# A change to a kernel

A Trainium2 kernel in Tile. Each change is traced through the code before it is run; then its result is given, and at the end why.

## The inputs

From the reference program:

~~~python
D_MODEL = 1024
BATCH = 1
SEQ = 1024
DEPTH = 2
N_MIXERS = 2
N_ATTN_LAYERS = (DEPTH + 1) // 2
N_HGRN_LAYERS = DEPTH // 2
ATTN_HEAD_DIM = 64
ATTN_HEADS = D_MODEL // ATTN_HEAD_DIM
DILATED_PATTERNS = ((128, 1), (512, 4), (2048, 16))
N_GROUPS = len(DILATED_PATTERNS)
ROPE_THETA = 10000.0
HGRN_EXPAND = 128
HGRN_HEADS = D_MODEL // HGRN_EXPAND
HGRN_DK = HGRN_EXPAND
HGRN_DV = D_MODEL // HGRN_HEADS
HGRN_CHUNK = 64
D_FF = 4 * D_MODEL
LN_EPS = 1e-5
RMS_EPS = 1e-6
DEEPNORM_ALPHA = (2 * DEPTH) ** 0.25
DEEPNORM_BETA = (8 * DEPTH) ** -0.25
kernel_name = 'hybrid_dilated_attn_hgrn2_deepnorm'
F32 = jnp.float32
_drawn_inputs = setup_inputs
def setup_inputs(seed: int = 0) -> dict:
    key = jax.random.key(seed)
    ks = jax.random.split(key, 13)
    d_attn_in = N_GROUPS * 3 * ATTN_HEADS * ATTN_HEAD_DIM
    d_attn_out = ATTN_HEADS * ATTN_HEAD_DIM
    d_hgrn_in = 2 * HGRN_HEADS * HGRN_DK + HGRN_HEADS * HGRN_DV
    d_hgrn_out = HGRN_HEADS * HGRN_DV
    nrm = lambda k, shape, scale: jax.random.normal(k, shape, F32) * scale
    return {
        'x': nrm(ks[0], (BATCH, SEQ, D_MODEL), 1.0),
        'attn_w_in': nrm(ks[1], (N_ATTN_LAYERS, D_MODEL, d_attn_in), D_MODEL ** -0.5),
        'attn_w_out': nrm(ks[2], (N_ATTN_LAYERS, d_attn_out, D_MODEL), d_attn_out ** -0.5 * DEEPNORM_BETA),
        'hgrn_w_in': nrm(ks[3], (N_HGRN_LAYERS, D_MODEL, d_hgrn_in), D_MODEL ** -0.5),
        'hgrn_w_out': nrm(ks[4], (N_HGRN_LAYERS, d_hgrn_out, D_MODEL), d_hgrn_out ** -0.5 * DEEPNORM_BETA),
        'hgrn_norm_g': 1.0 + nrm(ks[5], (N_HGRN_LAYERS, d_hgrn_out), 0.02),
        'lb_logits': nrm(ks[6], (DEPTH, HGRN_HEADS * HGRN_DK), 0.1),
        'ln_mix_g': 1.0 + nrm(ks[7], (DEPTH, D_MODEL), 0.02),
        'ln_mix_b': nrm(ks[8], (DEPTH, D_MODEL), 0.02),
        'ln_ffn_g': 1.0 + nrm(ks[9], (DEPTH, D_MODEL), 0.02),
        'ln_ffn_b': nrm(ks[10], (DEPTH, D_MODEL), 0.02),
        'ffn_w_up': nrm(ks[11], (DEPTH, D_MODEL, D_FF), D_MODEL ** -0.5),
        'ffn_w_down': nrm(ks[12], (DEPTH, D_FF, D_MODEL), D_FF ** -0.5 * DEEPNORM_BETA),
    }
def setup_inputs(seed=0):
    import zlib
    import numpy as np
    out = dict(_drawn_inputs(seed))
    spreads = {}
    factors = {'hgrn_norm_g': 60.239, 'lb_logits': 8.0}
    for name, (base, spread) in spreads.items():
        noise = np.random.default_rng([zlib.crc32(name.encode()), seed]).standard_normal(out[name].shape)
        drawn = base * np.exp(spread * noise) if base else spread * noise
        out[name] = __import__('jax').numpy.asarray(drawn.astype(out[name].dtype))
    for name, factor in factors.items():
        out[name] = (out[name] * factor).astype(out[name].dtype)
    return out
~~~

## The kernel

This version passes the check below. Parts that the changes do not touch are left out, as marked.

~~~python
import math
from contextlib import ExitStack
import concourse.bass as bass
import concourse.tile as tile
from concourse import mybir
from concourse.masks import make_identity
from concourse._compat import with_exitstack
F32 = mybir.dt.float32
F32R = mybir.dt.float32r
U8 = mybir.dt.uint8
AF = mybir.ActivationFunctionType
ALU = mybir.AluOpType
AX = mybir.AxisListType
P = 128
D = 1024
S = 1024
NK = D // P
# ... lines 18 to 20 left out
GORD = (2, 1, 0)
NG = 3
FF = 4096
NFF = FF // P
ALPHA = 4 ** 0.25
LN_EPS = 1e-5
# ... lines 27 to 35 stand in the diff
NAHEAD = 8
NSTAY = 4
LATE = 2
LOADUP = 6
SPLITUP = 3
HOLD = 5
# ... lines 42 to 45 left out
LOADW = 8
SPLITW = 5
UNIT0 = 3
KEEP = {9: 2, 11: 3, 13: 4, 15: 5, 18: 6}
RESIDENT = 2
MIX = ((20, 21, 21, 24, 25, 30, 31, 32, 33, 33, 34, 35, 35, 36),
# ... lines 52 to 58 stand in the diff
    ctx: ExitStack,
    tc: tile.TileContext,
    x: bass.AP,
    xT: bass.AP,
    w_attn: bass.AP,
    w_attn_out: bass.AP,
# ... lines 65 to 76 left out
    masks: bass.AP,
    cmask: bass.AP,
    smask: bass.AP,
    bsel: bass.AP,
    out: bass.AP,
):
# ... lines 83 to 89 stand in the diff
    def U(name, dt=F32):
        return up.tile([P, 1024], dt, name=name, tag="u")
    def bank(tag, name):
        return ps.tile([P, 512], F32, name=name, tag=tag, bufs={"mm": 3, "s": 2, "pt": 2, "o": 1}[tag])
    def small(shape, name, bufs=4, dt=F32):
        return sp.tile(shape, dt, name=name, tag=name, bufs=bufs)
    act = nc.scalar.activation
    class in_order:
        def __init__(self, engines):
            self.engines = engines
        def __enter__(self):
            self.first = len(nc.cur_bb.bb.instructions)
        def __exit__(self, *_):
            before = {}
            for i in list(nc.cur_bb.bb.instructions)[self.first:]:
                if i.engine in self.engines:
                    if i.engine in before:
                        tc.add_manual_dep(i, before[i.engine], mybir.DependencyInfo(
                            mybir.DependencyClass.NoSync, mybir.DependencyReason.DATA), reason="in_order")
                    before[i.engine] = i.name
# ... lines 110 to 118 left out
    def split(raw, hi, lo):
        act(hi, raw, AF.Copy)
        nc.vector.tensor_sub(lo, raw, hi.bitcast(F32))
    def w_load(ap, name):
        raw = U(name + "r")
        nc.sync.dma_start(raw, ap)
        hi = U(name + "h", F32R)
        lo = U(name + "l", F32R)
        split(raw, hi, lo)
        return hi, lo
    class XT:
        def __init__(self, name):
            self.hi = [U(name + "h", F32R) for _ in range(NK // 2)]
            self.lo = [U(name + "l", F32R) for _ in range(NK // 2)]
        def h(self, k, c=slice(0, 512)):
            return self.hi[k // 2][:, (k % 2) * 512 + c.start:(k % 2) * 512 + c.stop]
        def l(self, k, c=slice(0, 512)):
            return self.lo[k // 2][:, (k % 2) * 512 + c.start:(k % 2) * 512 + c.stop]
    def new_xT(half, name):
        return XT(name)
    def proj(w, xs):
        wh = w[0].rearrange("p (k c) -> p k c", c=P)
        wl = w[1].rearrange("p (k c) -> p k c", c=P)
        o = bank("mm", "pmm")
        for k in range(NK):
            nc.tensor.matmul(o, wh[:, k], xs.h(k), start=k == 0, stop=False)
            nc.tensor.matmul(o, wh[:, k], xs.l(k), start=False, stop=False)
            nc.tensor.matmul(o, wl[:, k], xs.h(k), start=False, stop=k == NK - 1)
        return o
    def rows(ps_t, a, w, t, dm, ks, start, stop):
        n = len(ks)
        for i, k in enumerate(ks):
            ah, al = a[k]
            wh, wl = w[k][:2]
            c = slice(dm * 512, dm * 512 + 512)
# ... lines 154 to 160 left out
    def ln_math(z, gB, bB, store=None):
        st = small([P, 2, 6], "lnst")
        for i in range(2):
            nc.vector.bn_stats(st[:, i], z[:, i * 512:(i + 1) * 512])
        mv = small([P, 2], "lnmv")
        nc.vector.bn_aggr(mv, st)
# ... lines 167 to 174 left out
        if store is not None:
            for i in range(2):
                c = slice(i * 512, i * 512 + 512)
# ... lines 178 to 182 left out
    def z_tr(z):
        out_ = []
        for j in range(2):
            pt = bank("pt", "lnpt")
# ... lines 187 to 189 left out
            out_.append(pt)
        return out_
    def put(his, los, src, c, eng=None):
        src = src.rearrange("p (k c) -> p k c", c=P)
        for i in range(2):
            hi = his[i].rearrange("p (k c) -> p k c", c=512)[:, :, c]
            lo = los[i].rearrange("p (k c) -> p k c", c=512)[:, :, c]
            act(hi, src[:, 2 * i:2 * i + 2], AF.Copy)
            (eng or nc.vector).tensor_sub(lo, src[:, 2 * i:2 * i + 2], hi.bitcast(F32))
    def ln_tr(t, z, xs):
        x_ = xs[t // 4]
        c = slice((t % 4) * P, (t % 4) * P + P)
        for j, pt in enumerate(z_tr(z)):
            put(x_.hi[2 * j:2 * j + 2], x_.lo[2 * j:2 * j + 2], pt, c)
    class Fast:
# ... lines 205 to 215 left out
        def keep(self, n, t):
# ... lines 217 to 219 left out
        def add(self, t, z):
            half, c = t // 4, slice((t % 4) * P, (t % 4) * P + P)
            first = not self.seen or self.seen[0] == half
            self.seen.append(half)
            v, g = nc.vector, nc.gpsimd
            p0, p1 = z_tr(z)
            def scratch(n):
                return wp.tile([P, 512], F32, name=f"fs{n}", tag="p" if n % 2 else "pts")
# ... lines 228 to 234 left out
            if first:
                a, b = ("11", "21") if half == 0 else ("12", "22")
                act(self.keep(a, t), p0, AF.Copy)
                act(self.keep(b, t), p1, AF.Copy)
                return
            t1, t2, t3, t4 = (scratch(n) for n in (1, 2, 3, 4))
            if half == 1:
# ... lines 242 to 244 left out
                g.tensor_sub(t1, w12, self.keep("11", t))
# ... lines 246 to 248 left out
                g.tensor_sub(t4, self.keep("21", t), t2)
            else:
                b22 = self.keep("22", t)
                v.tensor_sub(t1, self.keep("12", t), p0)
                g.tensor_sub(t3, b22, self.keep("12", t))
# ... lines 254 to 259 left out
    def parts_of(src, name):
        t = U(name, F32R)
        split(src, t[:, 0:512], t[:, 512:1024])
        return t
    def attention(pre, hc):
# ... lines 265 to 267 left out
        groups = [units[i:i + 2] for i in range(0, len(units), 2)]
# ... lines 269 to 271 left out
        pairs = [[(block(u, 1), block(u, 0)) for u in us] + [(block(us[0], 2), block(us[1], 2))] for us in groups]
        ORDA = (2, 1, 6, 7, 4, 5, 3)
        seq = [(gi, i, j) for gi in range(len(groups)) for i in ORDA for j in range(3)]
        L, R = slice(0, 512), slice(512, 1024)
        xtd = dp.tile([7, 2, P, 2048], F32, name="xtd")
        opT, xr, xc = {}, {}, {}
        def load_x(b, q, cs=(slice(0, 1024),)):
            half, k0 = int(b[1]) - 1, (int(b[0]) - 1) * 2048 + q * 1024
            xr.setdefault(b, []).append(U("x" + b))
# ... lines 281 to 286 left out
        def make_T(i):
# ... lines 288 to 296 left out
            src = xc.pop(src) if src == "T3" or src == "T4" else xc[src] if src in xc else xr[src]
            hi = [U("xh", F32R) for _ in range(2)]
            lo = [U("xl", F32R) for _ in range(2)]
            for q in range(2):
                if i == 2:
                    for c in (L, R):
                        split(src[q][:, c], hi[q][:, c], lo[q][:, c])
                else:
                    split(src[q], hi[q], lo[q])
            return hi, lo
        def keep_T(m):
            for n, part in enumerate(opT[m]):
                for q in range(2):
                    nc.sync.dma_start(xtd[ORDA[m] - 1, n][:, q * 1024:(q + 1) * 1024], part[q].bitcast(F32))
        def get_T(m, n):
            if m >= 7 * len(groups):
# ... lines 313 to 326 left out
        raw, H = {}, {}
        def load_w(n):
            if n >= len(seq):
                return
            gi, i, j = seq[n]
            for half in {1: (0,), 2: (0,), 6: (0, 1), 7: (0, 1), 3: (0, 1), 5: (1,), 4: (1,)}[i]:
                if (gi, j, half) not in raw:
                    raw[gi, j, half] = U("w" + "ab"[half])
                    nc.sync.dma_start(raw[gi, j, half], w_attn[pairs[gi][j][half]])
# ... lines 336 to 340 left out
        def split_w_(n):
            if n >= len(seq):
                return
            gi, i, j = seq[n]
            v = nc.vector
            a = [raw[gi, j, half][:, c] if (gi, j, half) in raw else None for half in (0, 1) for c in (L, R)]
            if i == 6:
                t = U("wc")
                s1, s2 = comb[gi, j] = t[:, L], t[:, R]
# ... lines 350 to 353 left out
            elif i == 4:
                s2 = comb[gi, j][1]
                v.tensor_sub(s2, raw[gi, j, 0][:, R], s2)
            src = a[{2: 1, 1: 0, 7: 2, 4: 3}[i]] if i in (2, 1, 7, 4) else comb[gi, j][0 if i == 5 else 1]
# ... lines 358 to 361 left out
        def low_w(n):
            if n in lows:
                v = nc.vector
                v.tensor_sub(H[n][:, R], lows.pop(n), H[n][:, L].bitcast(F32))
# ... lines 366 to 373 left out
        def constants2():
            selw = wp.tile([P, 512], F32, name="selw", tag="p")[:, :NG * P]
# ... lines 376 to 384 left out
        def rope(e, g, nm):
            rot = U("rot")
            for b4 in range(4):
                o = (b4 ^ 1) * 32
                nc.sync.dma_start(rot[b4 * 32:b4 * 32 + 32, :], e[o:o + 32, :])
            qT = U(nm)
# ... lines 391 to 397 stand in the diff
            def vtrans():
                vn = U("vn")
                for j in range(2):
                    pt = bank("pt", "vpt")
                    for i in range(4):
                        b = j * 4 + i
                        nc.tensor.transpose(pt[:, i * P:(i + 1) * P], vT[:, b * P:(b + 1) * P], ident)
                    act(vn[:, j * 512:(j + 1) * 512], pt, AF.Copy)
                st["vn"] = vn
            def qk(b0):
                sb = [bank("s", "s").rearrange("p (b k) -> p b k", b=2) for _ in range(2)]
                for j in range(2):
                    b = b0 + j
                    prev = has_prev(b)
                    n = 256 if prev else 128
                    k0 = (b - 1 if prev else b) * P
                    for h in range(2):
                        nc.tensor.matmul(sb[h][:, j, :n], qT[h * HD:(h + 1) * HD, b * P:(b + 1) * P],
                                         kT[h * HD:(h + 1) * HD, k0:k0 + n], start=True, stop=True,
                                         skip_group_check=True)
                for j in range(2):
                    b = b0 + j
                    prev = has_prev(b)
                    n = 256 if prev else 128
                    m = mask[:, 0:256] if prev else (mask[:, 256:384] if g == 2 else mask[:, 128:256])
                    p = wp.tile([P, 2, 256], F32, name="p", tag="p")
                    for h in range(2):
                        nm = sS[:, 0, h, b:b + 1]
                        nc.vector.tensor_tensor_reduce(p[:, h, :n], sb[h][:, j, :n], m, -0.125, 3.0e38,
                                                       op0=ALU.add, op1=ALU.min, accum_out=nm)
                    for h in range(2):
                        act(p[:, h, :n], p[:, h, :n], AF.Exp, bias=sS[:, 0, h, b:b + 1], scale=-1.0,
                            accum_out=sS[:, 1, h, b:b + 1])
                    st["p", b] = p
            def ptr(b):
                p = st.pop(("p", b))
                nb = 2 if has_prev(b) else 1
                pt = bank("pt", "ppt")
                for h in range(2):
                    for i in range(nb):
                        nc.tensor.transpose(pt[:, (h * nb + i) * P:(h * nb + i + 1) * P],
                                            p[:, h, i * P:(i + 1) * P], ident)
                pts = wp.tile([P, 512], F32, name="pts", tag="pts")
                act(pts[:, :2 * nb * P], pt[:, :2 * nb * P], AF.Copy)
                st["pt", b] = pts
            def pv(b):
                if b % 4 == 0:
                    st["o"] = bank("o", "o")
                o = st["o"]
                pts = st.pop(("pt", b))
                nb = 2 if has_prev(b) else 1
                for i in range(nb):
                    kb = b - nb + 1 + i
                    for h in range(2):
                        nc.tensor.matmul(o[h * HD:(h + 1) * HD, (b % 4) * P:(b % 4 + 1) * P],
                                         st["vn"][:, kb * P + h * HD:kb * P + (h + 1) * HD],
                                         pts[:, (h * nb + i) * P:(h * nb + i + 1) * P],
                                         start=i == 0, stop=i == nb - 1, skip_group_check=True)
                if b % 4 == 3:
                    hb = b // 4
                    d = DIL[g]
                    if d == 1:
                        act(og[:, hb * 512:(hb + 1) * 512], o, AF.Copy)
                    else:
# ... lines 462 to 467 stand in the diff
                [lambda: pv(0), lambda: pv(1), lambda: qk(4), lambda: ptr(2), lambda: ptr(3)],
                [lambda: pv(2), lambda: pv(3), lambda: qk(6), lambda: ptr(4), lambda: ptr(5)],
                [lambda: pv(4), lambda: pv(5), lambda: ptr(6), lambda: ptr(7)],
                [lambda: pv(6), lambda: pv(7)],
            ]
        def combine_tr(pr, g, sS, ml):
            pt = bank("pt", "mpt")
            nc.tensor.transpose(pt[:32, 0:P], sS.rearrange("p w a b -> p (w a b)"), ident)
            sr = small([32, P], "sr", 2)
            act(sr, pt[:32, 0:P], AF.Copy)
            yield
            md = mdram[pr, g]
            nc.sync.dma_start(md.rearrange("w h (b q) -> (w h b) q", q=P), sr)
            yield
# ... lines 482 to 490 left out
            yield
        def combine(pr, ml):
# ... lines 493 to 504 left out
            yield
# ... lines 506 to 509 left out
            yield
# ... lines 511 to 513 left out
            fh = wp.tile([P, 512], F32R, name="fh", tag="p")[:16, :NG * P].rearrange("p (g t) -> p g t", t=P)
            fl = wp.tile([P, 512], F32R, name="fl", tag="pts")[:16, :NG * P].rearrange("p (g t) -> p g t", t=P)
            act(fh, l, AF.Copy)
            yield
            v.tensor_sub(fl, l, fh.bitcast(F32))
            yield
            for g in range(NG):
                for i, f in enumerate((fh, fl)):
# ... lines 522 to 524 left out
            yield
        def combine_mul(pr, og, hb):
            c = slice(hb * 512, hb * 512 + 512)
            acc = og[0]
            for g in GORD:
                fb = bank("pt", "fb")
                nc.tensor.matmul(fb, sel[:, g * P:(g + 1) * P], frow[:, c], start=True, stop=True)
                nc.vector.tensor_mul(og[g][:, c], og[g][:, c], fb)
                yield
            nc.vector.tensor_add(og[2][:, c], og[2][:, c], og[1][:, c])
            nc.vector.tensor_add(acc[:, c], acc[:, c], og[2][:, c])
            yield
            if hb:
                if pr < SPILL[0]:
                    nc.sync.dma_start(ond[0, pr], acc)
                    oN.append(ond[0, pr])
                else:
                    oN.append(acc)
            yield
        oN = []
        fill = {}
        def at(slot, f):
            fill.setdefault(slot, []).append(f)
        ep, acc, part = {}, {}, {}
        ml, ogs = {}, {}
# ... lines 550 to 554 left out
        def product(n):
            gi, i, j = seq[n]
            begin, end = i in (2, 1, 5), i in (2, 4, 3)
            if begin:
                acc[j] = bank("mm", "pmm")
            o, w = acc[j], H.pop(n)
            hi, lo = opT[n // 3]
            for k in range(4):
                wh, wl = w[:, k * P:(k + 1) * P], w[:, 512 + k * P:512 + (k + 1) * P]
                c = slice(k % 2 * 512, k % 2 * 512 + 512)
                nc.tensor.matmul(o, wh, hi[k // 2][:, c], start=begin and k == 0, stop=False, skip_group_check=True)
                nc.tensor.matmul(o, wh, lo[k // 2][:, c], start=False, stop=False, skip_group_check=True)
                nc.tensor.matmul(o, wl, hi[k // 2][:, c], start=False, stop=end and k == 3, skip_group_check=True)
            v = nc.vector
            if i == 2:
                ep[gi, j, 0] = U("vT" if j == 2 else "e")
                if j == 2:
                    part[0] = U("vp")
            if i == 6:
                ep[gi, j, 1] = U("vT" if j == 2 else "e")
            dx, dy = (DIL[u[1]] for u in groups[gi]) if j == 2 else (1, 1)
            ex, ey = ep[gi, j, 0], ep.get((gi, j, 1))
# ... lines 577 to 600 left out
        res = {}
        tail = []
        def unit_work(gi, a, base):
            pr, g = groups[gi][a]
            if pr not in ml:
                ml[pr] = small([16, 2, NG, P], "ml", 1)
                ogs[pr] = [None] * NG
            sS = small([P, 2, 2, 8], "stats", 3)
            adds = {}
            def rope_of(t):
# ... lines 611 to 617 stand in the diff
            work = []
            later = [lambda: [f() for f in work.pop(0)] for _ in range(5)]
            trs = combine_tr(pr, g, sS, ml[pr])
            stats = [lambda: next(trs, None)] * 3
            mix = []
            if g == GORD[-1]:
                steps = combine(pr, ml[pr])
                mix = [lambda: next(steps, None)] * 5
                for hb in range(2):
                    muls = combine_mul(pr, ogs[pr], hb)
                    mix += [lambda muls=muls: next(muls, None)] * (4 + hb)
# ... lines 629 to 634 stand in the diff
        for c in (R, L):
            for j in range(3):
                if (c, j) != (R, 0):
                    first_w(j, c)
            if c == R:
# ... lines 640 to 645 left out
        for n in range(LOADW):
            load_w(n)
        for n in range(SPLITW):
            split_w_(n)
            if n <= SPLITW - 2:
# ... lines 651 to 656 stand in the diff
            if j == 1 and n // 3 >= 5:
                get_T(n // 3 + 2, 0)
            if j == 2 and n // 3 >= 5:
                get_T(n // 3 + 2, 1)
            if n == 11:
                constants()
            if n == 30:
# ... lines 664 to 672 stand in the diff
            if n in KEEP:
                keep_T(KEEP[n])
            product(n)
            for f in fill.pop(n, []):
                f()
            low_w(n + SPLITW - 2)
            split_w_(n + SPLITW)
            if n % 21 == 14:
                last = gi == len(groups) - 1
                base = n + 7
                work = [unit_work(gi, a, base) for a in range(2)]
                for a in range(2):
                    adds, rope_of, core, stats, mix = work[a]
                    steps = [f for t in range(2) for f in (lambda rope_of=rope_of, t=t: rope_of(t),
                                                           lambda adds=adds, t=t: adds[t][0](),
                                                           lambda adds=adds, t=t: adds[t][1]())]
                    if last:
                        both = [lambda f=f: (f[0](), f[1]()) for f in (steps[1:3], steps[4:6])]
                        tail.append(([steps[0], both[0], steps[3], both[1]], core, stats, mix))
                        continue
                    for k, f in zip(ROPES[a], steps):
                        at(base + k, f)
                    for k, f in enumerate(core):
# ... lines 696 to 717 stand in the diff
            self.w, self.raw, self.xo = {}, {}, [None, None]
        def load_w(self, k):
            raw = U("wor")
# ... lines 721 to 741 stand in the diff
            nc.sync.dma_start(raw[:, c], self.w_dram[k][:, c])
            split(raw[:, c], hi[:, c], lo[:, c])
            if dm == 1:
                self.w[k] = (hi, lo)
        def load(self, k, oN, h):
            if k >= SPILL[self.mixer]:
                self.raw[k] = oN[k]
                return
            self.raw[k] = U("onr")
            c = slice(h * 512, h * 512 + 512)
            nc.sync.dma_start(self.raw[k][:, c], oN[k][:, c])
        def split_k(self, k, h):
            if self.xo[h] is None:
                self.xo[h] = new_xT(h, self.name + "o")
            split(self.raw[k][:, h * 512:(h + 1) * 512], self.xo[h].h(k), self.xo[h].l(k))
        def pre(self, oN):
            for k in range(NPRE):
                self.load(k, oN, 0)
# ... lines 760 to 766 stand in the diff
        name = pr.name
        split_k = pr.split_k
        for k in range(NK):
# ... lines 770 to 781 stand in the diff
                zt = U("z")
                nc.sync.dma_start(zt, resid(len(z)))
                z.append(zt)
        load_z(2)
        parts = {}
        total = max(len(fill), 1)
# ... lines 788 to 793 stand in the diff
                    f()
                count[1] += 1
        def stage_a(tiles, ks):
            os = [bank("mm", "pmm") for _ in tiles]
            for k in ks:
                for (t, dm), o in zip(tiles, os):
                    rows(o, a, w, t, dm, (k,), k == ks[0], k == ks[-1])
                    tick()
            for (t, dm), o in zip(tiles, os):
                c = slice(dm * 512, dm * 512 + 512)
                nc.vector.scalar_tensor_tensor(z[t][:, c], z[t][:, c], ALPHA, o, op0=ALU.mult, op1=ALU.add)
                parts[t, dm] = ks
        ahead = [k for k in range(NK)]
        def second(n):
            for _ in range(n):
                if ahead and len(oN) > ahead[0]:
# ... lines 810 to 818 stand in the diff
                pr.load_w(k)
                pr.split_w(k, 1)
            k = len(ks)
            if k < 7 and len(oN) > k and k < len(w):
                pr.raw[k] = oN[k]
                split_k(k, 0)
                ks = ks + [k]
            stage_a([(t, dm)], ks)
            if n >= EARLY[pr.mixer]:
                second(2)
        while len(w) < NK:
            k = len(w)
            pr.load_w(k)
            pr.split_w(k, 1)
# ... lines 833 to 844 stand in the diff
        def fin(t, dms=(0, 1)):
            load_z(t)
            for dm in dms:
                o = bank("mm", "pmm")
                c = slice(dm * 512, dm * 512 + 512)
                old = parts.get((t, dm), [])
                rows(o, a, w, t, dm, [k for k in range(NK) if k not in old], True, True)
                if old:
                    nc.vector.tensor_add(z[t][:, c], o, z[t][:, c])
                else:
                    nc.vector.scalar_tensor_tensor(z[t][:, c], z[t][:, c], ALPHA, o, op0=ALU.mult, op1=ALU.add)
            if 1 in dms:
# ... lines 857 to 870 stand in the diff
        tr(3)
        fin(6, (1,))
        fin(7)
        late = []
        for t in (4, 5, 6, 7):
            late += [None] * LATE + [lambda t=t: tr(t)]
        return xn, late
    def ffn(li, xf, late, res, gB_ap, bB_ap, last, pre=None):
# ... lines 879 to 881 left out
        NP = NFF // 2
        v, g = nc.vector, nc.gpsimd
        L, R = slice(0, 512), slice(512, 1024)
        seq = [(p, i) for p in range(NAHEAD) for i in (1, 2)]
        seq += [(p, i) for p in range(NAHEAD) for i in (6, 5, 7, 4, 3)]
        seq += [(p, i) for p in range(NAHEAD, NP) for i in (1, 6, 2, 7, 5, 4, 3)]
        raw, comb, H = {}, {}, {}
        st = [{} for _ in range(NP)]
        def key(p, half, i):
            return p, half, p < NAHEAD and i < 3
        def load_up(n):
            if n >= len(seq):
                return
            p, i = seq[n]
            if i == 6 and NSTAY <= p < NAHEAD:
                t = st[p]["a"] = U("upa")
# ... lines 898 to 904 left out
        def split_up(n):
            if n >= len(seq):
                return
            p, i = seq[n]
# ... lines 909 to 915 left out
            if i in (6, 7):
                c1 = wp.tile([P, 512], F32, name="wc1", tag="p")
                c2 = wp.tile([P, 512], F32, name="wc2", tag="pts")
# ... lines 919 to 927 left out
        def high_up(p, i, src):
            t = H[p, i] = U("H", F32R)
            act(t[:, L], src, AF.Copy)
            lows.append((t, src))
        lows = []
        def low_up():
            while lows:
                t, src = lows.pop(0)
                v.tensor_sub(t[:, R], src, t[:, L].bitcast(F32))
        def pair_tile(p, name):
            if name not in st[p]:
                st[p][name] = U("up" + name)
            return st[p][name][:, L], st[p][name][:, R]
        def acc(p, i):
            n = "A" if i < 3 else "B" if i in (6, 7) else "D" if i == 4 else "C"
            if n not in st[p]:
                even = ("mm", "mm", "mm")
                odd = ("s", "s", "o")
                tags = odd if p % 2 else even
                st[p][n] = bank("mm" if p < NAHEAD and n == "A" else tags["ABCD".index(n) % 3], "pup")
            return st[p][n]
# ... lines 949 to 955 left out
        def product_up(n):
            p, i = seq[n]
            o, w, b = acc(p, i), H.pop((p, i)), NB[i - 1]
            begin, end = i in (1, 6, 5, 4), i in (2, 7, 4, 3)
            for k in range(4):
                wh, wl = w[:, k * P:(k + 1) * P], w[:, 512 + k * P:512 + (k + 1) * P]
                nc.tensor.matmul(o, wh, xf.h(b, k), start=begin and k == 0, stop=False, skip_group_check=True)
                nc.tensor.matmul(o, wh, xf.l(b, k), start=False, stop=False, skip_group_check=True)
                nc.tensor.matmul(o, wl, xf.h(b, k), start=False, stop=end and k == 3, skip_group_check=True)
# ... lines 965 to 977 left out
            elif i == 7:
                u3, c22 = pair_tile(p, "c")
                v.tensor_add(u3, o, p1)
                if p < NAHEAD:
                    v.tensor_add(c22, st[p]["C"], u3)
# ... lines 983 to 999 left out
        def sum_up(n):
            for f, o_, a_, b_, p, name in [sums.pop(0) for _ in range(min(n, len(sums)))]:
                f(o_, a_, b_)
                store(p, name, o_)
        ORD = (1, 6, 7, 5, 4, 2)
        PASS = ((0, 1), (2,), (3,))
        steps = [(i, j, (0, 1, 2, 3)) for i in ORD for j in range(NP)]
        steps += [(3, j, qs) for qs in PASS for j in range(NP)]
# ... lines 1008 to 1012 left out
        def load_down(n):
            if n >= len(steps):
                return
            i, j, qs = steps[n]
# ... lines 1017 to 1112 left out
        def mix(t, c, other):
# ... lines 1114 to 1117 left out
        def tr(t):
            if xn[t // 4] is None:
                xn[t // 4] = new_xT(t // 4, f"f{li}n")
            ln_tr(t, z[t], xn)
# ... lines 1122 to 1200 left out
        order = in_order((mybir.EngineType.PE, mybir.EngineType.DVE, mybir.EngineType.SP, ))
# ... lines 1202 to 1219 left out
        order = in_order(())
# ... lines 1221 to 1231 left out
    def hgrn_consts():
# ... lines 1233 to 1239 left out
        mx = c8("mx")
# ... lines 1241 to 1297 left out
    def hgrn(xs, late, consts, pre, gw):
# ... lines 1299 to 1304 left out
        order, loaded, prefetch = gw.order, gw.loaded, gw.prefetch
        def head_pieces(hd, kd, kd2, qd, vT, dec, oNt):
            st = {}
            def trans(src, name):
                d = U(name)
                for j in range(2):
                    pt = bank("pt", "hpt")
# ... lines 1312 to 1315 left out
                st[name] = d
            def amat(j):
                s = bank("s", "as")
# ... lines 1319 to 1323 left out
            def kv(j):
                if j == 0:
                    st["S"] = [U("stA"), U("stB")]
                kb = [bank("s" if j else "pt", "kvps") for _ in range(2)]
                cs = [c for c in range(j * 8, j * 8 + 8) if c < NCH - 1]
                for c in cs:
                    r = slice((c % 2) * CH, (c % 2) * CH + CH)
                    t = c // 2
                    nc.tensor.matmul(kb[c % 2][:, (t % 4) * P:(t % 4 + 1) * P], st["k2n"][r, t * P:(t + 1) * P],
                                     st["vn"][r, t * P:(t + 1) * P], start=True, stop=True, skip_group_check=True)
# ... lines 1334 to 1341 left out
            def state(c):
                return st["S"][c // 8][:, (c % 8) * P:(c % 8 + 1) * P]
            def omat(j):
                o = bank("o" if j == 0 else "s", "ho")
                for i in range(4):
                    t = j * 4 + i
                    cs = slice(i * P, (i + 1) * P)
                    nc.tensor.matmul(o[:, cs], aTs[j][:, cs], st["vn"][:, t * P:(t + 1) * P],
# ... lines 1350 to 1355 left out
                sq = wp.tile([P, 512], F32, name="sq", tag="p")
# ... lines 1357 to 1366 left out
                on = wp.tile([P, 512], F32, name="on", tag="pts")
                nc.vector.tensor_mul(on.rearrange("p (t e) -> p t e", e=P), o.rearrange("p (t e) -> p t e", e=P),
                                     w[:, 3].unsqueeze(2).broadcast_to([P, 4, P]))
                st["on", j] = on
            def otr(j):
                on = st.pop(("on", j))
                pt = bank("pt", "opt")
                for i in range(4):
                    nc.tensor.transpose(pt[:, i * P:(i + 1) * P], on[:, i * P:(i + 1) * P], ident)
# ... lines 1376 to 1378 left out
            return [
                [lambda: trans(vT, "vn"), lambda: amat(0), lambda: amat(1), lambda: trans(kd2, "k2n")],
# ... lines 1381 to 1386 left out
        oN = []
# ... lines 1388 to 1390 left out
        for hd in range(8):
# ... lines 1392 to 1399 left out
            for t, h in slots:
# ... lines 1401 to 1405 left out
                if bi == len(order) - 1 and h == 1 and hd:
                    pre(oN)
# ... lines 1408 to 1411 left out
                if pend:
                    for f in pend.pop(0):
                        f()
                if late:
                    late.pop(0)()
# ... lines 1417 to 1454 left out
            oNt = U("oN")
            oN.append(ond[1, hd] if hd < SPILL[1] else oNt)
            new = head_pieces(hd, cur["kd"], cur["kd2"], cur["qd"], e[2], cur["dec"], oNt)
            pend = [(pend[i] if i < len(pend) else []) + new[i] for i in range(len(new))]
        return oN, pend
    ond = dp.tile([2, NK, P, S], F32, name="ond")
    hds = [dp.tile([7, NFF // 2, P, 512], F32, name=f"hd{i}") for i in range(2)]
    p1d = dp.tile([2, NAHEAD, P, 512], F32, name="p1d")
    x1d = dp.tile([S, D], F32, name="x1d")
    x3d = dp.tile([S, D], F32, name="x3d")
# ... lines 1465 to 1479 stand in the diff
    import numpy as np
    f = np.float32
    half = HD // 2
    inv = (f(10000.0) ** (-np.arange(half, dtype=f) * f(2.0 / HD))).astype(f)
    ang = inv[:, None] * np.arange(S, dtype=f)[None, :]
# ... lines 1485 to 1502 left out
def _arrays(inputs):
    import numpy as np
    i = {k: np.asarray(v) for k, v in inputs.items()}
    def cols(w):
        n = w.shape[-1] // P
        return w.reshape(NK, P, n, P).transpose(2, 1, 0, 3).reshape(n, P, NK * P)
    x = i["x"][0]
    xt = x.T.reshape(NK, P, 2, 512).transpose(2, 1, 0, 3).reshape(2, P, NK * 512)
    arr = {
# ... lines 1512 to 1514 left out
        "w_attn_out": i["attn_w_out"][0].reshape(NK, P, D),
        "w_hgrn": cols(i["hgrn_w_in"][0]),
        "w_hgrn_out": i["hgrn_w_out"][0].reshape(NK, P, D),
# ... lines 1518 to 1543 left out
~~~

## The check

Each version is built for the chip and then run in the instruction-level simulator with its race detector on. The run must end, and the outputs must be finite and agree with the reference within bounds. A version can fail by a data race, a semaphore race, a deadlock, NaN or inf, wrong values, a read of memory that it has not written, or a refusal by the build. The simulator fills memory that was never written with NaN and refuses most reads of bytes that still belong to an earlier tile. Tile gives a tile its slot at its first write; tiles of one tag take their slots in the order in which the code first writes them, while other ready work may be reordered; a deadlock over slots is found when the kernel is built.

## Change 1, to the kernel above

~~~diff
--- before.py
+++ after.py
@@ -27,9 +27,10 @@
 RMS_EPS = 1e-6
 CH = 64
 NCH = S // CH
-NSLOT = 50
+NSLOT = 49
 NPRE = 2
-PREA = 3
+PREA = 6
+PINSP = 228
 SPILL = (6, 5)
 NKA = (6, 7)
 EARLY = (2, 0)
@@ -52,7 +53,12 @@
        (30, 31, 33, 34, 35, 37, 38, 39, 41, 41, 42, 42, 42, 43))
 STATS = ((12, 13, 15), (21, 22, 24))
 ROPES = ((-5, -3, -3, -1, 1, 2), (5, 7, 7, 9, 11, 11))
-ROPES0 = ((-5, -2, -1, 2), (-4, 0, 1, 4))
+MIX0 = (20, 21, 21, 22, 23, 25, 26, 27, 27, 28, 29, 30, 30, 31)
+ROPES0 = ((-5, -2, -2, 0), (-4, -1, -1, 0))
+TCORE = ((3, 9, 15, 21, 27, 33), (6, 12, 18, 24, 30, 36))
+TROPE = (1, 5)
+TSTATS = ((25, 26, 30), (28, 29, 33))
+TMIX = (38, 40, 41, 43, 44, 48, 49, 50, 51, 52, 53, 54, 55, 55)
 OFFS = ((1, 3, 5, 7, 9, 11), (10, 12, 14, 16, 18, 20))
 @with_exitstack
 def trunk_kernel(
@@ -83,7 +89,7 @@
     nc = tc.nc
     cp = ctx.enter_context(tc.tile_pool(name="cp", bufs=1))
     up = ctx.enter_context(tc.tile_pool(name="up", bufs=NSLOT))
-    wp = ctx.enter_context(tc.tile_pool(name="wp", bufs=3))
+    wp = ctx.enter_context(tc.tile_pool(name="wp", bufs=4))
     sp = ctx.enter_context(tc.tile_pool(name="sp", bufs=4))
     ps = ctx.enter_context(tc.tile_pool(name="ps", bufs=1, space=bass.MemoryType.PSUM))
     dp = ctx.enter_context(tc.tile_pool(name="dp", bufs=1, space=bass.MemoryType.DRAM))
@@ -391,7 +397,7 @@
             nc.vector.tensor_mul(cls(qT, g), nat(e, g), nat(cosT, g))
             return qT, (lambda: nc.vector.tensor_mul(rot, rot, sinT),
                         lambda: nc.vector.tensor_add(cls(qT, g), cls(qT, g), nat(rot, g)))
-        def pieces(pr, g, qT, kT, vT, og, sS):
+        def pieces(pr, g, qT, kT, vT, og, sS, last):
             st = {}
             def has_prev(b):
                 return (g == 0 and b > 0) or (g == 1 and b % 2 == 1)
@@ -462,6 +468,15 @@
                         r = d // 2
                         act(og.rearrange("p (n r) -> p r n", r=d)[:, hb * r:(hb + 1) * r, :],
                             o.rearrange("p (r n) -> p r n", r=r), AF.Copy)
+            if last:
+                return [
+                    [lambda: qk(0), vtrans],
+                    [lambda: ptr(0), lambda: ptr(1), lambda: qk(2)],
+                    [lambda: pv(0), lambda: pv(1), lambda: ptr(2), lambda: ptr(3), lambda: qk(4)],
+                    [lambda: pv(2), lambda: pv(3), lambda: ptr(4), lambda: ptr(5), lambda: qk(6)],
+                    [lambda: pv(4), lambda: pv(5), lambda: ptr(6), lambda: ptr(7)],
+                    [lambda: pv(6), lambda: pv(7)],
+                ]
             return [
                 [lambda: qk(0), vtrans],
                 [lambda: qk(2), lambda: ptr(0), lambda: ptr(1)],
@@ -611,7 +626,8 @@
                 res[a, t], adds[t] = rope(ep.pop((gi, a, 0 if t == 1 else 1)), g, "qT" if t == 0 else "kT")
             def begin():
                 ogs[pr][g] = U("og")
-                p = pieces(pr, g, res.pop((a, 0)), res.pop((a, 1)), ep.pop((gi, 2, a)), ogs[pr][g], sS)
+                p = pieces(pr, g, res.pop((a, 0)), res.pop((a, 1)), ep.pop((gi, 2, a)), ogs[pr][g], sS,
+                           gi == len(groups) - 1)
                 for f in p[0]:
                     f()
                 work.extend(p[1:])
@@ -629,6 +645,7 @@
             return adds, rope_of, [begin] + later, stats, mix
         order = in_order((mybir.EngineType.PE, mybir.EngineType.DVE))
         order.__enter__()
+        queue = in_order((mybir.EngineType.SP,))
         load_x("21", 0, (L, R))
         first_w(0, R)
         load_x("21", 1, (L, R))
@@ -651,6 +668,8 @@
                 low_w(n)
         for n in range(len(seq)):
             gi, i, j = seq[n]
+            if n == PINSP:
+                queue.__enter__()
             load_w(n + LOADW)
             if j == 0 and n // 3 < 6:
                 get_T(n // 3 + 1, 1)
@@ -664,9 +683,9 @@
                 constants2()
             if n == 36:
                 hc.append(hgrn_consts())
-            if n == len(seq) - 2 * PREA - 3:
+            if n == len(seq) - 3 * PREA - 4:
                 early = pre(oN)
-            if n >= len(seq) - 2 * PREA - 1:
+            if n >= len(seq) - 3 * PREA - 4:
                 next(early, None)
             if n == 0:
                 get_T(2, 0)
@@ -696,22 +715,27 @@
                         at(base + UNIT0 + OFFS[a][k], f)
                     for k, f in zip(STATS[a], stats):
                         at(base + k, f)
-                    for k, f in zip(MIX[a], mix):
+                    for k, f in zip(MIX0 if gi == len(groups) - 2 else MIX[a], mix):
                         at(base + k, f)
                 if last:
                     for a in range(2):
                         for k, f in list(zip(ROPES0[a], tail[a][0])):
-                            if k < -1:
+                            if k < 0:
                                 at(base + k, f)
                                 tail[a][0].remove(f)
-        order.__exit__()
         (ra, ca, sa, _), (rb, cb, sb_, mx) = tail
-        done = [f for n in sorted(fill) for f in fill[n]]
-        mine = [[ra[0]], [rb[0], rb[1]], [ra[1]], [ca[0], rb[2]], [ca[1]], [cb[0]], [ca[2]], [cb[1]], [ca[3]], [cb[2]],
-                [ca[4]] + sa, [cb[3]], [ca[5]], [cb[4]] + sb_, [cb[5]], mx[:1], mx[1:3], mx[3:5], [],
-                mx[5:7], mx[7:10], mx[10:]]
-        lists = [done[k:k + 1] + (mine[k] if k < len(mine) else []) for k in range(max(len(done), len(mine)))]
-        return oN, lists
+        events = {}
+        def on(ts, fs):
+            for t, f in zip(ts, fs):
+                events.setdefault(t, []).append(f)
+        for n in sorted(fill):
+            on([3 * (n - len(seq))] * len(fill[n]), fill[n])
+        on(TROPE, (ra[0], rb[0]))
+        for a, (core, stats) in enumerate(((ca, sa), (cb, sb_))):
+            on(TCORE[a], core)
+            on(TSTATS[a], stats)
+        on(TMIX, mx)
+        return oN, events, (order, queue)
     class Out:
         def __init__(self, w_dram, name, mixer):
             self.w_dram, self.name, self.mixer = w_dram, name, mixer
@@ -721,21 +745,29 @@
             self.w[k] = (U("woh", F32R), U("wol", F32R), raw)
             self.split_w(k, 0)
         def pre_steps(self, oN):
-            for k in range(PREA):
-                self.load(k, oN, 0)
-                raw = U("wor")
-                self.w[k] = (None, None, raw)
-                nc.sync.dma_start(raw[:, :512], self.w_dram[k][:, :512])
-            def steps():
-                for k in range(PREA):
-                    raw = self.w[k][2]
-                    hi, lo = U("woh", F32R), U("wol", F32R)
-                    self.w[k] = hi, lo, raw
-                    split(raw[:, :512], hi[:, :512], lo[:, :512])
-                    yield
-                    self.split_k(k, 0)
-                    yield
-            return steps()
+            for n in range(3 * PREA + 4):
+                k, step = divmod(n, 3)
+                if step == 0 and k < PREA:
+                    self.load(k, oN, 0)
+                    self.load_raw(k)
+                if n >= 4:
+                    k, step = divmod(n - 4, 3)
+                    if step == 1:
+                        self.split_k(k, 0)
+                    else:
+                        self.split_raw(k, step // 2)
+                yield
+        def load_raw(self, k):
+            self.w[k] = (U("wor"),)
+            nc.sync.dma_start(self.w[k][0], self.w_dram[k])
+        def split_raw(self, k, dm):
+            if dm == 0:
+                self.w[k] = (U("woh", F32R), U("wol", F32R)) + self.w[k]
+            hi, lo, raw = self.w[k]
+            c = slice(dm * 512, dm * 512 + 512)
+            split(raw[:, c], hi[:, c], lo[:, c])
+            if dm == 1:
+                self.w[k] = (hi, lo)
         def split_w(self, k, dm):
             hi, lo, raw = self.w[k]
             c = slice(dm * 512, dm * 512 + 512)
@@ -760,7 +792,7 @@
                 self.load_w(k)
             for k in range(NPRE):
                 self.split_k(k, 0)
-    def outproj_ln(pr, oN, fill, resid, gB_ap, bB_ap, keep):
+    def outproj_ln(pr, oN, fill, orders, resid, gB_ap, bB_ap, keep):
         a = {}
         w = pr.w
         xo = pr.xo
@@ -770,12 +802,13 @@
             a[k] = (lambda t, k=k: xo[t // 4].h(k, slice((t % 4) * P, (t % 4) * P + P)),
                     lambda t, k=k: xo[t // 4].l(k, slice((t % 4) * P, (t % 4) * P + P)))
         nka = NKA[pr.mixer]
-        for k in range((PREA, NPRE)[pr.mixer], nka):
-            pr.load(k, oN, 0)
-            pr.load_w(k)
-            split_k(k, 0)
-        for k in range(nka):
-            pr.split_w(k, 1)
+        if not orders:
+            for k in range(NPRE, nka):
+                pr.load(k, oN, 0)
+                pr.load_w(k)
+                split_k(k, 0)
+            for k in range(nka):
+                pr.split_w(k, 1)
         z = []
         def load_z(t):
             while len(z) <= min(t, 7):
@@ -788,6 +821,11 @@
         count = [0, 0]
         ticks = 3 * nka + 5 * 7
         def tick():
+            if orders:
+                for f in fill.pop(count[0], []):
+                    f()
+                count[0] += 1
+                return
             count[0] += 1
             while fill and count[1] * ticks < count[0] * total:
                 for f in fill.pop(0):
@@ -810,9 +848,32 @@
                     k = ahead.pop(0)
                     pr.load(k, oN, 1)
                     split_k(k, 1)
+        def tail():
+            def on(t, f):
+                fill.setdefault(t, []).append(f)
+            for n, k in enumerate((6, 7)):
+                on(4 + 6 * n, lambda k=k: pr.load_raw(k))
+                for dm in range(2):
+                    on(26 + 12 * n + 2 * dm, lambda k=k, dm=dm: pr.split_raw(k, dm))
+            for k in range(6):
+                on(4 * k, lambda k=k: pr.load(k, oN, 1))
+                on(19 + 3 * k, lambda k=k: split_k(k, 1))
+            for n, k in enumerate((6, 7)):
+                on(32 + 24 * n, lambda k=k: (pr.load(k, oN, 0), split_k(k, 0)))
+                on(34 + 23 * n, lambda k=k: split_k(k, 1))
+            stage_a([(0, 0), (1, 0), (2, 0)], list(range(6)))
+            for t, dm in [(0, 1), (1, 1), (2, 1), (3, 0), (3, 1), (4, 0), (4, 1)]:
+                load_z(max(t, 1) + 1)
+                stage_a([(t, dm)], list(range(6 if t < 3 else 7)))
+            assert not fill, sorted(fill)
+            for o in orders:
+                o.__exit__()
+        if orders:
+            tail()
         ks = list(range(nka))
-        stage_a([(0, 0), (1, 0), (2, 0)], ks)
-        for n, (t, dm) in enumerate([(0, 1), (1, 1), (2, 1), (3, 0), (3, 1)]):
+        if not orders:
+            stage_a([(0, 0), (1, 0), (2, 0)], ks)
+        for n, (t, dm) in enumerate([] if orders else [(0, 1), (1, 1), (2, 1), (3, 0), (3, 1)]):
             load_z(max(t, 1) + 1)
             if n in (1, 3) and len(w) < NK:
                 k = len(w)
@@ -833,12 +894,13 @@
         while fill:
             for f in fill.pop(0):
                 f()
-        for k in range(len(ks), NK):
+        for k in range(len(ks), NK if not orders else 0):
             pr.raw[k] = oN[k]
             split_k(k, 0)
         gB = bcast_rows(gB_ap, "gB")
         bB = bcast_rows(bB_ap, "bB")
-        second(NK)
+        if not orders:
+            second(NK)
         xn = Fast(name + "f")
         def tr(t):
             xn.add(t, z[t])
@@ -857,14 +919,23 @@
                 ln_math(z[t], gB, bB)
                 nc.sync.dma_start(keep[t * P:(t + 1) * P, :], z[t])
         fin(0)
-        fin(4, (0,))
-        fin(1)
-        fin(4, (1,))
-        fin(2)
-        fin(5, (0,))
-        fin(3)
-        tr(0)
-        fin(5, (1,))
+        if orders:
+            fin(1)
+            fin(5, (0,))
+            fin(2)
+            fin(5, (1,))
+            fin(3)
+            tr(0)
+            fin(4)
+        else:
+            fin(4, (0,))
+            fin(1)
+            fin(4, (1,))
+            fin(2)
+            fin(5, (0,))
+            fin(3)
+            tr(0)
+            fin(5, (1,))
         tr(1)
         tr(2)
         fin(6, (0,))
@@ -1465,15 +1536,15 @@
     x5d = dp.tile([S, D], F32, name="x5d")
     pr = Out(w_attn_out, "a", 0)
     hc = []
-    oN, fill = attention(pr.pre_steps, hc)
-    xf, late = outproj_ln(pr, oN, fill, lambda t: x[t * P:(t + 1) * P, :],
+    oN, fill, orders = attention(pr.pre_steps, hc)
+    xf, late = outproj_ln(pr, oN, fill, orders, lambda t: x[t * P:(t + 1) * P, :],
                           ln_mix_g[0], ln_mix_b[0], x1d)
     hc = hc[0]
     gw = GateW()
     xs, late = ffn(0, xf, late, x1d, ln_ffn_g[0], ln_ffn_b[0], False, lambda: gw.prefetch(0))
     pr = Out(w_hgrn_out, "h", 1)
     oN, fill = hgrn(xs, late, hc, pr.pre, gw)
-    xf, late = outproj_ln(pr, oN, fill, lambda t: x3d[t * P:(t + 1) * P, :],
+    xf, late = outproj_ln(pr, oN, fill, None, lambda t: x3d[t * P:(t + 1) * P, :],
                           ln_mix_g[1], ln_mix_b[1], x5d)
     ffn(1, xf, late, x5d, ln_ffn_g[1], ln_ffn_b[1], True)
 def _constants():
~~~

### Trace

1. The hunks, in order.
- `NSLOT` goes 50 to 49, `PREA` 3 to 6, and `PINSP = 228` is new.
- New tables are `MIX0`, `ROPES0`, `TCORE`, `TROPE`, `TSTATS`, `TMIX`.
- `wp` goes from 3 to 4 buffers per tag (tags "p", "pts").
- `pieces` gets `last`, with another list of core pieces.
- `queue = in_order((SP,))` is entered at n == 228. Early output-projection work now starts at `len(seq) - 3 * PREA - 4`.
- `order.__exit__()` leaves `attention`. `done`/`mine` become `events`, keyed by tick, and both orders are returned.
- `pre_steps` is rewritten, with `load_raw` and `split_raw`.
- `outproj_ln` takes `orders`, pops events in `tick`, and gets `tail()`. The `fin` order changes for the attention case.
- The callers pass `orders` or `None`.

2. Space. One "u" slot is `[P, 1024]` F32, 4096 bytes per partition. The visible `wp` tags hold `[P, 512]` or `[P, 2, 256]` F32, 2048 bytes each, so one more buffer on two tags costs 4096. The sum is unchanged for the printed tags.

3. Does the `pre_steps` generator match its callers? The printed arithmetic needs len(seq). With 8 head pairs times 3 patterns there are 24 units, 12 groups, and 12·21 = 252 entries; the `units` line is left out, but pair and group counts support this. `early` is made at n = 230 and advanced for 230..251, 22 times. The generator has 22 yields. First trip n=0 loads k=0; at n=4 `split_raw(0, 0)` creates woh/wol; at n=5 `split_k(0, 0)`; at n=6 `split_raw(0, 1)`. The last, n=21, gives divmod(17, 3) = (5, 2), so `split_raw(5, 1)`. All six weights are complete.

4. Is `oN[5]` present when k=5 is loaded, at n=245? Taking pattern order per pair, pair 5 ends in group 8, base 189, last `MIX[1]` entry 43, so the append is at 232. It precedes the load.

5. Ropes of the last group: base = 252. Entries below zero go to 247, 250, 250 for a=0 and 248, 251, 251 for a=1. `rope_of(1)` for a=0 needs product i=3, j=0, at n=249; for a=1 it needs j=1 at n=250. Both have been issued by then. The leftover element of each list is the kT addition pair, placed at ticks 1 and 5, before `begin` at ticks 3 and 6. That closes on `on(TROPE, (ra[0], rb[0]))`.

6. Ticks available: 3·6 = 18 in the first `stage_a`, 3·6 = 18 for the three t<3 calls, 4·7 = 28 for the rest, 64 in all (0..63). The largest event key is 57, from `34 + 23 * n`. The assertion on `fill` holds. Pair 6 is appended at (262-252)·3 = 30 and loaded at 32. Pair 7 is appended at 55 and loaded at 56. `a` and `w` for k=6 are used from (3, 0), whose ticks start at 36: `split_k(6, 0)` at 32 and `split_raw(6, 1)` at 28 precede it.

7. Stats against cores: in the `last` list qk(6) sits in piece 3, at ticks 21 and 24. `TSTATS` starts at 25 and 28. The mix begins at 38, after the last cores at 33 and 36. No statistic is read before it is written.

8. wp tags in the tail. Tick 3 allocates two "p" tiles for a=0 and tick 6 two for a=1, making four. Tick 9 runs `ptr(0), ptr(1)` before `qk(2)`, so two are freed first. "pts": two at 9, two at 12; at 15 `pv(0), pv(1)` free two before `ptr(2), ptr(3)`. Four buffers just suffice, including `fh`/`fl` of pair 6 at ticks 0 to 6.

9. PSUM tags under the same interleave. `bank` gives `"o": 1`. In `pv`, `if b % 4 == 0: st["o"] = bank("o", "o")`; the bank is held until the copy at `if b % 4 == 3`. `st` is per unit. For a=0 the pieces fall at TCORE[0] = (3, 9, 15, 21, 27, 33): pv(0), pv(1) at 15 and pv(2), pv(3) at 21. For a=1, TCORE[1] = (6, 12, 18, 24, 30, 36): pv(0), pv(1) at 18. So unit 1 first writes its "o" tile at 18, while unit 0's "o" tile is still to be written at 21 and copied after that.

10. Can the matmul at 18 step aside? The order object covers PE and DVE: `order = in_order((mybir.EngineType.PE, mybir.EngineType.DVE))`. Its exit is now only in `tail()`, after every `stage_a`: `for o in orders: o.__exit__()`. That exit walks all instructions since `__enter__` and makes each PE instruction depend on the preceding one. The matmuls of ticks 15, 18, 21 are all inside. Therefore unit 0's pv(2) on PE must follow unit 1's pv(0). Unit 1's pv(0) needs the sole "o" slot, released only after unit 0's pv(2), pv(3) and the copy. This is a cycle.

11. Check against the former text, since it also interleaved: `mine` had `[cb[2]]`, then `[ca[4]] + sa`, then `[cb[3]]`, so unit 0's pv(4) opened "o" while unit 1's was open. There `order.__exit__()` ran before those pieces were emitted, so PE instructions were not chained and pv(2) of unit 1 could be scheduled past the waiting one. In the pinned main loop `OFFS` = (1,3,5,7,9,11),(10,12,14,16,18,20): unit 0's pv pieces are at 5, 7, 9, 11 and unit 1's begin at 14, never overlapping. The change removes the first protection, and the tail does not have the second.

12. Other tail tags, briefly. The three "mm" banks of the first `stage_a` are freed by DVE after tick 17, and the event functions printed use "s", "pt", "o" rather than "mm". "s" banks are filled and drained within one `qk`. The pinned SP order and the 49 "u" slots cannot be fully counted because of omitted lines; no second fault is claimed.

13. Weighing: values, statistics and tick counts line up. The single "o" bank with interleaved ticks 15/18/21 under a chained PE order is independent of timing, and is met while the schedule is built. The forecast is a slot deadlock.

Verdict before the run: it deadlocks (chance of passing: 5 in 100).

### Result

The version deadlocked.

~~~text
DeadlockException: Deadlock detected!
Tile o_9886 (needed by I-9887, InstMatmult from kernel.py::458) is waiting for a slot of tag 'o' (without tag= or offset=, a tile's tag is its name) of pool 'ps' (bufs=1); all of that tag's slots are held by o_9831.
If the tiles on a line above must be live at the same time, raise bufs= for their tag or give some of them another tag.
  line 1611, in kernel: with _tile.TileContext(nc) as tc:
~~~

## Trying a fix

Steps 9 and 10 found it: o_9831, likely unit 0's bank opened at tick 15, holds the one 'o' slot that o_9886, unit 1's at 18, needs for I-9887. A repair can let each bank's two pieces finish first; PSUM's eight banks are all taken, so "o" is not simply given one more, and here `TCORE` changes.

~~~diff
--- before.py
+++ after.py
@@ -56,5 +56,5 @@
 MIX0 = (20, 21, 21, 22, 23, 25, 26, 27, 27, 28, 29, 30, 30, 31)
 ROPES0 = ((-5, -2, -2, 0), (-4, -1, -1, 0))
-TCORE = ((3, 9, 15, 21, 27, 33), (6, 12, 18, 24, 30, 36))
+TCORE = ((3, 9, 15, 18, 27, 30), (6, 12, 21, 24, 33, 36))
 TROPE = (1, 5)
 TSTATS = ((25, 26, 30), (28, 29, 33))
~~~

The "o" banks now span ticks 15 to 18, 21 to 24, 27 to 30 and 33 to 36, never two at once. Each unit still holds at most two "p" and two "pts" tiles, qk(6) precedes the statistics at 25 and 28, and both `og` tiles end before the mix at 38. No "u" tile of a unit lives longer. The 49 "u" slots under the pinned queue cannot be counted whole and remain the main risk. Chance of passing: 82 in 100.

The patched version passed the check.

The run confirms that moving four entries of `TCORE` ends the deadlock in the check; the patched version was not run on a chip. It also clears the forecast's main risk, the 49 "u" slots under the pinned queue, without counting them. One sentence before the run is false: unit 0's `og` is a "u" tile, its first write moves from tick 21 to tick 18, and the mix still reads it at the same ticks, so it holds its slot longer. The patch cures the fault, adds no dependency and keeps the rest of the change. It gives up the strict alternation of the two units' pieces after tick 12.

## Why change 1 failed

The rule is that a tile needs a free slot at its first write, and a slot comes free only after the last use of the tile in it. Instructions chained on an engine cannot pass one that waits for a slot. The first part comes from `bufs` in `bank`, the second from `in_order`. Before the change, `order.__exit__()` ran before the tail's pieces were issued, so later matmuls could pass the waiting one.

On a chip. The build stops while the instructions are being ordered, so no program exists and nothing reaches a chip.

The trace in hindsight. The trace's forecast was right, and for the true cause. Steps 9 and 10 decided it, and step 11 correctly named what protected the earlier version. A recount agrees on 22 generator yields, 64 ticks and a largest key of 57. Step 1 wrongly lists `ROPES0` among the new tables: it stood there before, and the change gives it other values. The forecast does not rest on this.

Steps 3 and 4 rest on the left-out `units` line. Step 8 counts four buffers although parts of `combine` are left out. Step 12 leaves the "u" slots and the SP order uncounted. The patched version keeps `NSLOT`, `wp` and the SP chain, and the check met no fault in them with the new ticks.

To carry over. When an in-order chain on an engine is extended over interleaved work, compare, for each tag, the first write and the last use of every unit's tile in written order with the tag's `bufs`. Interleaving that worked only because later matmuls could pass a waiting one deadlocks once chained.
